# A change to a kernel

A Trainium2 kernel in Tile. Each change is traced through the code before it is run; then its result is given, and at the end why.

## The inputs

From the reference program:

~~~python
D_MODEL = 2048
BATCH = 1
SEQ = 512
DEPTH = 1
N_MIXERS = 2
GRID_W = 64
NA_HEADS = 16
NA_HEAD_DIM = D_MODEL // NA_HEADS
WIN_H = 8
WIN_W = 16
ML_PROJ_FACTOR = 2
ML_INNER = ML_PROJ_FACTOR * D_MODEL
ML_HEADS = 4
ML_HEAD_DIM = ML_INNER // ML_HEADS
ML_QKV_BLOCK = 4
ML_CONV_K = 4
ML_CHUNK = 64
MLP_HIDDEN = 4 * D_MODEL
RMS_EPS = 1e-6
LN_EPS = 1e-5
kernel_name = 'hybrid_natten_mlstm_encoder'
_drawn_inputs = setup_inputs
def setup_inputs(seed: int = 0) -> dict:
    key = jax.random.key(seed)
    ks = iter(jax.random.split(key, 32))
    nrm = lambda shape, s: jax.random.normal(next(ks), shape, jnp.float32) * s
    n_a = (DEPTH + N_MIXERS - 1) // N_MIXERS
    n_m = DEPTH // N_MIXERS
    D, I, NH = D_MODEL, ML_INNER, ML_HEADS
    f_bias = jnp.tile(jnp.linspace(3.0, 6.0, NH, dtype=jnp.float32), 2)
    return {
        'x': nrm((BATCH, SEQ, D), 1.0),
        'norm_mix': 1.0 + nrm((DEPTH, D), 0.02),
        'norm_mlp': 1.0 + nrm((DEPTH, D), 0.02),
        'na_w_qkv': nrm((n_a, D, 3 * D), D ** -0.5),
        'na_q_gain': 1.0 + nrm((n_a, NA_HEAD_DIM), 0.02),
        'na_k_gain': 1.0 + nrm((n_a, NA_HEAD_DIM), 0.02),
        'na_rel_bias': nrm((n_a, NA_HEADS, 2 * WIN_H - 1, 2 * WIN_W - 1), 0.1),
        'na_w_o': nrm((n_a, D, D), D ** -0.5),
        'ml_w_up': nrm((n_m, D, 2 * I), D ** -0.5),
        'ml_conv_w': nrm((n_m, ML_CONV_K, I), ML_CONV_K ** -0.5),
        'ml_conv_b': nrm((n_m, I), 0.02),
        'ml_w_q': nrm((n_m, I // ML_QKV_BLOCK, ML_QKV_BLOCK, ML_QKV_BLOCK), ML_QKV_BLOCK ** -0.5),
        'ml_w_k': nrm((n_m, I // ML_QKV_BLOCK, ML_QKV_BLOCK, ML_QKV_BLOCK), ML_QKV_BLOCK ** -0.5),
        'ml_w_v': nrm((n_m, I // ML_QKV_BLOCK, ML_QKV_BLOCK, ML_QKV_BLOCK), ML_QKV_BLOCK ** -0.5),
        'ml_w_ig': nrm((n_m, 3 * I, 2 * NH), (3 * I) ** -0.5),
        'ml_b_ig': nrm((n_m, 2 * NH), 0.1),
        'ml_w_fg': nrm((n_m, 3 * I, 2 * NH), (3 * I) ** -0.5),
        'ml_b_fg': f_bias[None, :] + nrm((n_m, 2 * NH), 0.1),
        'ml_out_norm': 1.0 + nrm((n_m, I), 0.02),
        'ml_skip': 1.0 + nrm((n_m, I), 0.02),
        'ml_w_down': nrm((n_m, I, D), I ** -0.5),
        'mlp_w1': nrm((DEPTH, D, MLP_HIDDEN), D ** -0.5),
        'mlp_w2': nrm((DEPTH, MLP_HIDDEN, D), MLP_HIDDEN ** -0.5),
    }
def setup_inputs(seed=0):
    import zlib
    import numpy as np
    out = dict(_drawn_inputs(seed))
    spreads = {}
    factors = {'norm_mix': 8.0,
     'norm_mlp': 8.889,
     'na_q_gain': 8.0,
     'na_k_gain': 8.0,
     'na_rel_bias': 3.809}
    for name, (base, spread) in spreads.items():
        noise = np.random.default_rng([zlib.crc32(name.encode()), seed]).standard_normal(out[name].shape)
        drawn = base * np.exp(spread * noise) if base else spread * noise
        out[name] = __import__('jax').numpy.asarray(drawn.astype(out[name].dtype))
    for name, factor in factors.items():
        out[name] = (out[name] * factor).astype(out[name].dtype)
    return out
~~~

## The kernel

This version passes the check below. Lines that stand in the diff are not repeated here, as marked.

~~~python
from contextlib import ExitStack
import numpy as np
import concourse.bass as bass
import concourse.tile as tile
from concourse import mybir
from concourse.masks import make_identity
from concourse._compat import with_exitstack
F32 = mybir.dt.float32
F32R = mybir.dt.float32r
AF = mybir.ActivationFunctionType
ALU = mybir.AluOpType
AX = mybir.AxisListType
P = 128
T = 512
D = 2048
KT = D // P
ROWS, COLS = 8, 64
HEADS = 16
WIN_W = 16
# ... lines 20 to 47 stand in the diff
    res = ctx.enter_context(tc.tile_pool(name="res", bufs=KT))
# ... lines 49 to 63 stand in the diff
    ones_r = {}
    for n in (P, D):
        tmp = ttile(f"ones_{n}")
        nc.vector.memset(tmp[:, :P], 1.0 / n)
        ones_r[n] = const.tile([P, P], F32R, name=f"ones_r_{n}")
# ... lines 69 to 102 stand in the diff
        side.append((pos[0] + lag, fn))
    def run_side(until):
        while True:
            due = sorted((s for s in side if s[0] <= until), key=lambda s: s[0])
            if not due:
                return
            for s in due:
# ... lines 110 to 408 stand in the diff
    }
    nc = bacc.Bacc("TRN2", target_bir_lowering=False, num_devices=1)
    arrays, args = {}, []
    for name, v in ins.items():
# ... lines 413 to 420 stand in the diff
~~~

## The check

Each version is built for the chip and then run in the instruction-level simulator with its race detector on. The run must end, and the outputs must be finite and agree with the reference within bounds. A version can fail by a data race, a semaphore race, a deadlock, NaN or inf, wrong values, a read of memory that it has not written, or a refusal by the build. The simulator fills memory that was never written with NaN and refuses most reads of bytes that still belong to an earlier tile. Tile gives a tile its slot at its first write; tiles of one tag take their slots in the order in which the code first writes them, while other ready work may be reordered; a deadlock over slots is found when the kernel is built. The race detector takes semaphore waits and drains, with what follows from them, as order. Queue order serves between TensorE's matmuls and transposes, except in the row-tile case below; on another engine it does not order a compute instruction's write after an earlier compute instruction's read, whatever the distance. It also counts as data races, when nothing orders them, two engines on one PSUM bank and 32-partition quadrant, reads included; two matmuls from different row tiles of one tiling mode into one bank and quadrant; and two Pool instructions in which different Q7 cores both read or both write the same 16 partitions, the cores being counted from each operand's start partition. A wait on an engine's compute instruction covers its earlier compute instructions. Most reads of SBUF or PSUM bytes last written under another tensor's name are refused, padding included.

## Change 1, to the kernel above

~~~diff
--- before.py
+++ after.py
@@ -20,28 +20,21 @@
 HID = 8192
 NCH = HID // D
 QB = 4
-CPB = COLS // QB
-NPC = 4
-KTP = KT // NPC
-BW = 48 * ROWS
+NG = D // T
 EPS = 1e-6
 SCALE = float(P) ** -0.5
 NEG = -3.0e38
-def window_masks():
-    def mask(block, first, width):
-        m = np.full((P, width * ROWS), NEG, np.float32)
-        for cl in range(CPB):
-            c0 = min(max(block * CPB + cl - WIN_W // 2, 0), COLS - WIN_W) - first
-            m[cl * ROWS:(cl + 1) * ROWS, c0 * ROWS:(c0 + WIN_W) * ROWS] = 0.0
-        return m
-    return np.concatenate([mask(0, 0, 32), mask(3, 32, 32)], axis=1), mask(1, 0, 48)
+KEYS = ((0, 3), (0, 1), (1, 2), (2, 3))
+REACH = ((0, 1), (1, 2), (2, 3), (3, 0))
+SPAN = ((0, 192, 64), (64, 320, 0), (192, 448, 0), (320, 512, 0))
 class Unit:
-    def __init__(self, name, src, act, done, early=False):
-        self.name, self.src, self.act, self.done, self.early = name, src, act, done, early
-        self.raw, self.parts, self.ps, self.piece = {}, {}, None, None
+    def __init__(self, name, src, act, done, kind):
+        self.name, self.src, self.act, self.done, self.kind = name, src, act, done, kind
+        self.n = KT // 4 if kind == "narrow" else KT
+        self.raw, self.parts, self.ps = {}, {}, None
+        self.load, self.before, self.after, self.lag = None, None, None, 0
 @with_exitstack
-def natten_mlp_kernel(ctx, tc, x, norm_mix, norm_mlp, w_qkv, q_gain, k_gain, bias, mask_ends, mask_inner,
-                      w_o, w1, w2, out):
+def natten_mlp_kernel(ctx, tc, x_t, gains, w_qkv, bias, w_o, w1, w2, out_t):
     nc = tc.nc
     const = ctx.enter_context(tc.tile_pool(name="const", bufs=1))
     act = ctx.enter_context(tc.tile_pool(name="act", bufs=KT))
@@ -49,15 +42,32 @@
     work = ctx.enter_context(tc.tile_pool(name="work", bufs=32))
     raw = ctx.enter_context(tc.tile_pool(name="raw", bufs=5))
     hl = ctx.enter_context(tc.tile_pool(name="hl", bufs=4))
-    small = ctx.enter_context(tc.tile_pool(name="small", bufs=4))
-    pmm = ctx.enter_context(tc.tile_pool(name="pmm", bufs=3, space=bass.MemoryType.PSUM))
-    pat = ctx.enter_context(tc.tile_pool(name="pat", bufs=5, space=bass.MemoryType.PSUM))
+    small = ctx.enter_context(tc.tile_pool(name="small", bufs=8))
+    psum = ctx.enter_context(tc.tile_pool(name="psum", bufs=8, space=bass.MemoryType.PSUM))
     def wtile(name, dt=F32):
         return work.tile([P, T], dt, tag="w", name=name)
     def bank(name):
-        return pat.tile([P, T], F32, tag="b", name=name)
+        return psum.tile([P, T], F32, tag="b", name=name)
     def ttile(name):
-        return small.tile([P, T], F32, tag="t", name=name, bufs=1)
+        return small.tile([P, T], F32, tag="t", name=name, bufs=2)
+    def pair(in_act, name):
+        if in_act:
+            return (act.tile([P, T], F32R, tag="h", name=f"{name}h"), act.tile([P, T], F32R, tag="l", name=f"{name}l"))
+        return wtile(f"{name}h", F32R), wtile(f"{name}l", F32R)
+    def split(src, name, in_act=False, gain=None):
+        h, l = pair(in_act, name)
+        if gain is None:
+            nc.scalar.activation(h, src, AF.Copy)
+            nc.vector.tensor_tensor(out=l, in0=src, in1=h.bitcast(F32), op=ALU.subtract)
+        else:
+            nc.scalar.activation(h, src, AF.Copy, scale=gain)
+            nc.vector.scalar_tensor_tensor(out=l, in0=src, scalar=gain, in1=h.bitcast(F32),
+                                           op0=ALU.mult, op1=ALU.subtract)
+        return h, l
+    gain = const.tile([P, 2 * KT + 2], F32, name="gain")
+    nc.scalar.dma_start(out=gain, in_=gains)
+    g_mix, g_mlp = gain[:, :KT], gain[:, KT:2 * KT]
+    g_q, g_k = gain[:, 2 * KT:2 * KT + 1], gain[:, 2 * KT + 1:]
     nc.scalar.preload_act_table_set("natural_log_exp_and_others")
     ident = const.tile([P, P], F32, name="ident")
     make_identity(nc, ident)
@@ -69,34 +79,6 @@
         nc.vector.tensor_copy(out=ones_r[n], in_=tmp[:, :P])
     eps = const.tile([P, 1], F32, name="eps")
     nc.vector.memset(eps, EPS)
-    g_mix = const.tile([P, KT], F32, name="g_mix")
-    g_mlp = const.tile([P, KT], F32, name="g_mlp")
-    g_q = const.tile([P, 1], F32, name="g_q")
-    g_k = const.tile([P, 1], F32, name="g_k")
-    for dst, src in ((g_mix, norm_mix), (g_q, q_gain), (g_k, k_gain), (g_mlp, norm_mlp)):
-        nc.gpsimd.dma_start(out=dst, in_=src.rearrange("(k p) -> p k", p=P))
-    x_v = x.rearrange("(r j c) d -> j c r d", r=ROWS, j=QB)
-    out_v = out.rearrange("(r j c) d -> j c r d", r=ROWS, j=QB)
-    def transposed(srcs, name):
-        ps = bank(name)
-        for j, s in enumerate(srcs):
-            nc.tensor.transpose(out=ps[:, j * P:(j + 1) * P], in_=s, identity=ident)
-        return ps
-    def pair(in_act, name):
-        if in_act:
-            return (act.tile([P, T], F32R, tag="h", name=f"{name}h"), act.tile([P, T], F32R, tag="l", name=f"{name}l"))
-        return wtile(f"{name}h", F32R), wtile(f"{name}l", F32R)
-    def split(src, name, in_act=False):
-        h, l = pair(in_act, name)
-        nc.scalar.activation(h, src, AF.Copy)
-        nc.vector.tensor_tensor(out=l, in0=src, in1=h.bitcast(F32), op=ALU.subtract)
-        return h, l
-    def split_gain(src, gain, name, in_act=False):
-        h, l = pair(in_act, name)
-        nc.scalar.activation(h, src, AF.Copy, scale=gain)
-        nc.vector.scalar_tensor_tensor(out=l, in0=src, scalar=gain, in1=h.bitcast(F32),
-                                       op0=ALU.mult, op1=ALU.subtract)
-        return h, l
     side = []
     pos = [0]
     def later(lag, fn):
@@ -110,299 +92,300 @@
                 side.remove(s)
                 s[1]()
     def load_raw(u, i):
-        if u.early:
-            t = work.tile([P, KTP, P], F32, tag="w", name=f"w_{u.name}_{i}")
-            nc.sync.dma_start(out=t, in_=u.src[i * KTP * P:(i + 1) * KTP * P].rearrange("(k p) n -> p k n", p=P))
-            u.raw[i] = t
-        elif i % 2 == 0:
-            t = raw.tile([P, 2 * KTP, P], F32, tag="raw", name=f"w_{u.name}_{i}")
-            nc.sync.dma_start(out=t, in_=u.src[i * KTP * P:(i + 2) * KTP * P].rearrange("(k p) n -> p k n", p=P))
-            u.raw[i], u.raw[i + 1] = t[:, :KTP], t[:, KTP:]
+        if i % 2:
+            return
+        t = raw.tile([P, 2, T], F32, tag="raw", name=f"w_{u.name}_{i}")
+        if u.load is not None and i == 0:
+            for m in range(2):
+                u.load(m)
+                nc.sync.dma_start(out=t[:, m], in_=u.src[m * P:(m + 1) * P])
+        elif u.kind != "narrow":
+            nc.sync.dma_start(out=t, in_=u.src[i * P:(i + 2) * P].rearrange("(k p) n -> p k n", p=P))
+        else:
+            nc.sync.dma_start(out=t.rearrange("p a (k n) -> p (a k) n", n=P),
+                              in_=u.src[i * T:(i + 2) * T].rearrange("(k p) n -> p k n", p=P))
+        if u.load is not None and i:
+            u.load(i)
+            u.load(i + 1)
+        u.raw[i], u.raw[i + 1] = t[:, 0], t[:, 1]
     def split_raw(u, i):
-        h = hl.tile([P, KTP, P], F32R, tag="wh", name=f"wh_{u.name}_{i}")
-        l = hl.tile([P, KTP, P], F32R, tag="wl", name=f"wl_{u.name}_{i}")
+        h = hl.tile([P, T], F32R, tag="wh", name=f"wh_{u.name}_{i}")
+        l = hl.tile([P, T], F32R, tag="wl", name=f"wl_{u.name}_{i}")
         s = u.raw.pop(i)
         nc.scalar.activation(h, s, AF.Copy)
         nc.vector.tensor_tensor(out=l, in0=s, in1=h.bitcast(F32), op=ALU.subtract)
         u.parts[i] = (h, l)
     def multiply(u, i):
         if u.ps is None:
-            u.ps = pmm.tile([P, T], F32, tag="mm", name=f"mm_{u.name}")
-        h, l = u.parts.pop(i)
-        for kk in range(KTP):
-            k = i * KTP + kk
+            u.ps = [bank(f"mm_{u.name}_{j}") for j in range(1 if u.kind == "narrow" else 4)]
+        wh, wl = u.parts.pop(i)
+        for n in range(4):
+            c = slice(n * P, (n + 1) * P)
+            k, ps = (4 * i + n, u.ps[0]) if u.kind == "narrow" else (i, u.ps[n])
             ah, al = u.act[k]
-            nc.tensor.matmul(out=u.ps, lhsT=h[:, kk, :], rhs=ah, start=(k == 0), stop=False)
-            nc.tensor.matmul(out=u.ps, lhsT=h[:, kk, :], rhs=al, start=False, stop=False)
-            nc.tensor.matmul(out=u.ps, lhsT=l[:, kk, :], rhs=ah, start=False, stop=(k == KT - 1))
+            if u.kind == "tokens":
+                ops = ((ah[:, c], wh), (ah[:, c], wl), (al[:, c], wh))
+            else:
+                ops = ((wh[:, c], ah), (wh[:, c], al), (wl[:, c], ah))
+            for m, (a, b) in enumerate(ops):
+                nc.tensor.matmul(out=ps, lhsT=a, rhs=b, start=(k == 0 and m == 0), stop=(k == KT - 1 and m == 2))
     def run(chunks):
-        AHEAD, LOAD = 3, 10
+        AHEAD, LOAD = 3, 9
         loaded = prepared = 0
-        for n, (u, i, before) in enumerate(chunks):
-            if before is not None:
-                before()
+        for n, (u, i) in enumerate(chunks):
             while loaded < min(n + LOAD + 1, len(chunks)):
-                load_raw(*chunks[loaded][:2])
+                load_raw(*chunks[loaded])
                 loaded += 1
+            if u.before is not None:
+                u.before(i)
             while prepared < min(n + AHEAD + 1, len(chunks)):
-                split_raw(*chunks[prepared][:2])
+                split_raw(*chunks[prepared])
                 prepared += 1
             multiply(u, i)
             pos[0] += 1
-            if u.piece is not None:
-                u.piece(i)
-            if i == NPC - 1 and u.early:
-                later(0, lambda u=u: u.done(u.ps))
-            elif i == NPC - 1:
+            if u.after is not None:
+                u.after(i)
+            if i == u.n - 1 and u.lag:
+                later(u.lag, lambda u=u: u.done(u.ps))
+            elif i == u.n - 1:
                 u.done(u.ps)
             run_side(pos[0])
-    def rsqrt_mean(sq, n, name, r, then, lag=2, in_act=False):
-        sh, sl = split(sq, f"sq_{name}", in_act)
-        def sums():
+    rstd = const.tile([P, T], F32, name="rstd")
+    def inverse_rms(sq, n, name, then, lag=2, in_act=False):
+        sh, sl = split(sq, f"{name}s", in_act)
+        def finish():
             ms = bank(f"ms_{name}")
             nc.tensor.matmul(out=ms, lhsT=ones_r[n], rhs=sh, start=True, stop=False)
             nc.tensor.matmul(out=ms, lhsT=ones_r[n], rhs=sl, start=False, stop=True)
-            y = act.tile([P, T], F32, tag="h", name=f"y_{name}") if in_act else wtile(f"y_{name}")
+            if in_act:
+                y, r = (act.tile([P, T], F32, tag=t, name=f"{name}{t}") for t in "hl")
+            else:
+                y, r = wtile(f"{name}y"), wtile(f"{name}n")
             nc.scalar.activation(y, ms, AF.Ln, bias=eps)
             nc.scalar.activation(y, y, AF.Exp, scale=-0.5)
             nc.vector.scalar_tensor_tensor(out=r, in0=y, scalar=-0.5, in1=y, op0=ALU.mult, op1=ALU.mult)
             nc.vector.scalar_tensor_tensor(out=r, in0=ms, scalar=eps, in1=r, op0=ALU.add, op1=ALU.mult)
             nc.vector.scalar_tensor_tensor(out=r, in0=r, scalar=1.5, in1=y, op0=ALU.add, op1=ALU.mult)
-            if then is not None:
-                then()
-        later(lag, sums)
-    xa = []
-    sqa = const.tile([P, T], F32, name="sqa")
-    rstd = const.tile([P, T], F32, tag="rstd", name="rstd")
-    def add_squares(k, src, sq):
-        nc.scalar.activation(sqa if k == 0 else sq, src, AF.Square)
+            then(y, r)
+        later(lag, finish)
+    xa, xt = [], {}
+    sq_sum = const.tile([P, T], F32, name="sq_sum")
+    r_mix = const.tile([P, QB], F32, name="r_mix")
+    def load_x(k):
+        xt[k] = wtile(f"x_{k}")
+        nc.sync.dma_start(out=xt[k], in_=x_t[k * P:(k + 1) * P])
+    def enter_x(k):
+        xa.append(split(xt[k], f"x{k}", in_act=True, gain=g_mix[:, k:k + 1]))
+    def add_square(k, total, src, sq):
+        nc.scalar.activation(sq if k else total, src, AF.Square)
         if k:
-            nc.gpsimd.tensor_tensor(out=sqa, in0=sqa, in1=sq, op=ALU.add)
-    xt = {}
-    def load_x(n):
+            nc.gpsimd.tensor_tensor(out=total, in0=total, in1=sq, op=ALU.add)
+    def keep_rstd(y, r):
+        nc.scalar.activation(rstd, r, AF.Copy)
+        ps = bank("r_mix")
         for j in range(QB):
-            xt[n, j] = wtile(f"x_{n}_{j}")
-            nc.scalar.dma_start(out=xt[n, j], in_=x_v[j, :, :, n * T:(n + 1) * T])
-    def enter_x(n):
-        def go():
-            for m in range(KTP):
-                k = n * KTP + m
-                ps = transposed([xt[n, j][:, m * P:(m + 1) * P] for j in range(QB)], f"xt_{k}")
-                xa.append(split_gain(ps, g_mix[:, k:k + 1], f"x{k}", in_act=True))
-                add_squares(k, ps, wtile(f"xsq_{k}") if k else None)
-            if n == 3:
-                rsqrt_mean(sqa, D, "x", rstd, None)
-        return go
-    masks = [wtile("mask_ends"), wtile("mask_inner")]
+            nc.tensor.transpose(out=ps[:, j * P:(j + 1) * P], in_=r[:, j * P:(j + 1) * P], identity=ident)
+        nc.vector.tensor_copy(out=r_mix, in_=ps[:, ::P])
+    oa = [None] * HEADS
+    heads_out = []
+    vs = {}
     bts = {}
+    def enter_heads(h0, h1):
+        for h in range(h0, h1):
+            oa[h] = split(heads_out[h], f"oa_{h}", in_act=True)
     def load_bias(h):
         if h < HEADS:
             bts[h] = wtile(f"bt_{h}")
-            nc.gpsimd.dma_start(out=bts[h][:, :BW], in_=bias[h])
-    oa = [None] * HEADS
+            nc.sync.dma_start(out=bts[h], in_=bias[h])
+    def v_done(g):
+        def done(ps):
+            vs[g] = [split(ps[j], f"v{g}_{j}", gain=r_mix[:, j:j + 1]) for j in range(QB)]
+        return done
     class Head:
         def __init__(self, h):
             self.h = h
-        def qk_done(self, which, gain):
+            self.p = {}
+        def normed(self, which, gain, then=None):
             def done(ps):
                 name = f"{which}{self.h}"
                 q = wtile(f"{name}r")
-                nc.vector.tensor_tensor(out=q, in0=ps, in1=rstd, op=ALU.mult)
+                nc.vector.tensor_tensor(out=q, in0=ps[0], in1=rstd, op=ALU.mult)
                 sq = wtile(f"{name}s")
                 nc.scalar.activation(sq, q, AF.Square)
-                r = wtile(f"{name}n")
-                def then():
-                    nc.vector.scalar_tensor_tensor(out=r, in0=q, scalar=gain, in1=r, op0=ALU.mult, op1=ALU.mult)
-                    setattr(self, which, split(r, name))
-                rsqrt_mean(sq, P, name, r, then)
+                def norm(y, r):
+                    cut = 64 if which == "q" else 0
+                    for dst, src in ((slice(cut, T), slice(0, T - cut)), (slice(0, cut), slice(T - cut, T))):
+                        if src.start < T:
+                            nc.vector.scalar_tensor_tensor(out=y[:, dst], in0=q[:, src], scalar=gain, in1=r[:, src],
+                                                           op0=ALU.mult, op1=ALU.mult)
+                    setattr(self, which, split(y, name))
+                inverse_rms(sq, P, name, norm)
+                if then is not None:
+                    then()
             return done
-        def v_done(self, ps):
+        def attend(self):
+            load_bias(self.h + 1)
+            later(3, lambda: self.scores(0))
+            later(4, lambda: self.scores(1))
+            later(6, self.transposed)
+            later(8, self.mix)
+        def scores(self, n):
             h = self.h
-            self.vt = wtile(f"vt_{h}")
-            nc.vector.tensor_tensor(out=self.vt, in0=ps, in1=rstd, op=ALU.mult)
-            self.bm = [wtile(f"bm_{h}_{i}") for i in range(2)]
-            bt = bts.pop(h)
-            me, mi = masks
-            nc.vector.tensor_tensor(out=self.bm[0][:, :256], in0=me[:, :256], in1=bt[:, 128:384], op=ALU.add)
-            nc.vector.tensor_tensor(out=self.bm[0][:, 256:], in0=me[:, 256:], in1=bt[:, 0:256], op=ALU.add)
-            nc.vector.tensor_tensor(out=self.bm[1][:, :BW], in0=mi[:, :BW], in1=bt[:, :BW], op=ALU.add)
-            load_bias(h + 1)
-            self.p = {}
-            later(1, self.values)
-            later(1, lambda: self.scores(0, ((0, 0, 256, 0), (3, 256, 256, 256))))
-            later(2, lambda: self.scores(1, ((1, 0, 384, 0),)))
-            later(3, lambda: self.scores(2, ((2, 128, 384, 0),)))
-            later(6, self.probabilities)
-            later(8, self.mix)
-        def values(self):
-            pv = transposed([self.vt[:, j * P:(j + 1) * P] for j in range(QB)], f"pv_{self.h}")
-            self.v = split(pv, f"v{self.h}")
-        def scores(self, n, blocks):
-            h, width = self.h, sum(w for _, _, w, _ in blocks)
             s = bank(f"s_{h}_{n}")
-            for b, k0, w, o in blocks:
-                q, k = ([z[:, b * P:(b + 1) * P] for z in self.q], [z[:, k0:k0 + w] for z in self.k])
-                nc.tensor.matmul(out=s[:, o:o + w], lhsT=q[0], rhs=k[0], start=True, stop=False)
-                nc.tensor.matmul(out=s[:, o:o + w], lhsT=q[0], rhs=k[1], start=False, stop=False)
-                nc.tensor.matmul(out=s[:, o:o + w], lhsT=q[1], rhs=k[0], start=False, stop=True)
-            m = len(blocks)
+            for i in range(2):
+                b = 2 * n + i
+                q = [z[:, b * P:(b + 1) * P] for z in self.q]
+                if b == 0:
+                    k = [z.rearrange("p (n m) -> p n m", m=P)[:, 0::3, :] for z in self.k]
+                else:
+                    k = [z[:, (b - 1) * P:(b + 1) * P] for z in self.k]
+                o = s[:, i * 256:(i + 1) * 256]
+                nc.tensor.matmul(out=o, lhsT=q[0], rhs=k[0], start=True, stop=False)
+                nc.tensor.matmul(out=o, lhsT=q[0], rhs=k[1], start=False, stop=False)
+                nc.tensor.matmul(out=o, lhsT=q[1], rhs=k[0], start=False, stop=True)
             t = wtile(f"t_{h}_{n}")
-            nc.vector.scalar_tensor_tensor(out=t[:, :width], in0=s[:, :width], scalar=SCALE,
-                                           in1=self.bm[min(n, 1)][:, :width], op0=ALU.mult, op1=ALU.add)
-            st = small.tile([P, 6], F32, tag="st", name=f"st_{h}_{n}", bufs=8)
-            nc.vector.tensor_reduce(out=st[:, 0:m], in_=t[:, :width].rearrange("p (b k) -> p b k", b=m),
-                                    axis=AX.X, op=ALU.max, negate=True)
-            for i, (_, _, w, o) in enumerate(blocks):
-                nc.scalar.activation(t[:, o:o + w], t[:, o:o + w], AF.Exp, bias=st[:, i:i + 1],
-                                     accum_out=st[:, 2 + i:3 + i])
-            nc.vector.reciprocal(out=st[:, 4:4 + m], in_=st[:, 2:2 + m])
-            for i, (b, _, w, o) in enumerate(blocks):
-                nc.vector.tensor_scalar(out=t[:, o:o + w], in0=t[:, o:o + w], scalar1=st[:, 4 + i:5 + i],
-                                        scalar2=None, op0=ALU.mult)
-                self.p[b] = t[:, o:o + w]
-        def probabilities(self):
+            halves = [t[:, i * 256:(i + 1) * 256] for i in range(2)]
+            if n == 0:
+                nc.vector.scalar_tensor_tensor(out=t, in0=s, scalar=SCALE, in1=bts[h], op0=ALU.mult, op1=ALU.add)
+            else:
+                bt = bts.pop(h)
+                for i in range(2):
+                    nc.vector.scalar_tensor_tensor(out=halves[i], in0=s[:, i * 256:(i + 1) * 256], scalar=SCALE,
+                                                   in1=bt[:, 256:], op0=ALU.mult, op1=ALU.add)
+            st = small.tile([P, 6], F32, tag="st", name=f"st_{h}_{n}")
+            nc.vector.tensor_reduce(out=st[:, 0:2], in_=t.rearrange("p (b k) -> p b k", b=2), axis=AX.X, op=ALU.max,
+                                    negate=True)
+            for i in range(2):
+                nc.scalar.activation(halves[i], halves[i], AF.Exp, bias=st[:, i:i + 1], accum_out=st[:, 2 + i:3 + i])
+            nc.vector.reciprocal(out=st[:, 4:6], in_=st[:, 2:4])
+            for i in range(2):
+                nc.vector.tensor_scalar(out=halves[i], in0=halves[i], scalar1=st[:, 4 + i:5 + i], scalar2=None,
+                                        op0=ALU.mult)
+                self.p[2 * n + i] = halves[i]
+        def transposed(self):
             h, p = self.h, self.p
-            tiles = ((1, (0, 1, 2)), (2, (1, 2, 3)), (0, (0, 1)), (3, (2, 3)))
-            first = (0, 0, 1, 2)
             self.pt = []
-            ps = None
-            for n, blocks in tiles:
-                if n != 3:
-                    ps, o = bank(f"pt_{h}_{n}"), 0
-                o0 = o
-                for b in blocks:
-                    k = (n - first[b]) * P
-                    nc.tensor.transpose(out=ps[:, o:o + P], in_=p[b][:, k:k + P], identity=ident)
-                    o += P
-                self.pt.append((n, blocks[0] * P, o0, o))
-                if n != 0:
-                    ph = wtile(f"ph_{h}_{n}", F32R)
-                    pl = wtile(f"pl_{h}_{n}", F32R)
-                    nc.scalar.activation(ph[:, :o], ps[:, :o], AF.Copy)
-                    nc.vector.tensor_tensor(out=pl[:, :o], in0=ps[:, :o], in1=ph[:, :o].bitcast(F32), op=ALU.subtract)
-                    if n == 3:
-                        self.pt[2] += (ph, pl)
-                    self.pt[-1] += (ph, pl)
+            for n in range(2):
+                ps = bank(f"pt_{h}_{n}")
+                for i in range(2):
+                    tile_ = 2 * n + i
+                    for m, b in enumerate(REACH[tile_]):
+                        key = KEYS[b].index(tile_) * P
+                        nc.tensor.transpose(out=ps[:, (2 * i + m) * P:(2 * i + m + 1) * P], in_=p[b][:, key:key + P],
+                                            identity=ident)
+                ph, pl = split(ps, f"p{h}_{n}")
+                self.pt += [(ph[:, :256], pl[:, :256]), (ph[:, 256:], pl[:, 256:])]
         def mix(self):
             h = self.h
             o = bank(f"o_{h}")
-            vh, vl = self.v
-            for i, (n, q0, o0, o1, ph, pl) in enumerate(self.pt):
-                dst = o[:, q0:q0 + o1 - o0]
-                vs = slice(n * P, (n + 1) * P)
-                last = i == len(self.pt) - 1
-                nc.tensor.matmul(out=dst, lhsT=vh[:, vs], rhs=ph[:, o0:o1], start=(i == 0), stop=False, skip_group_check=True)
-                nc.tensor.matmul(out=dst, lhsT=vh[:, vs], rhs=pl[:, o0:o1], start=False, stop=False, skip_group_check=True)
-                nc.tensor.matmul(out=dst, lhsT=vl[:, vs], rhs=ph[:, o0:o1], start=False, stop=last, skip_group_check=True)
+            c = slice((h % 4) * P, (h % 4 + 1) * P)
+            for n, (ph, pl) in enumerate(self.pt):
+                vh, vl = (z[:, c] for z in vs[h // 4][n])
+                q0, q1, off = SPAN[n]
+                ph, pl, dst = ph[:, off:off + q1 - q0], pl[:, off:off + q1 - q0], o[:, q0:q1]
+                for m, (a, b) in enumerate(((vh, ph), (vh, pl), (vl, ph))):
+                    nc.tensor.matmul(out=dst, lhsT=a, rhs=b, start=(n + m == 0), stop=(n == 3 and m == 2),
+                                     skip_group_check=True)
             r = res.tile([P, T], F32, tag="r", name=f"at_{h}")
             nc.scalar.activation(r, o, AF.Copy)
             heads_out.append(r)
             if h == HEADS - 1:
                 enter_heads(h, HEADS)
-    heads_out = []
-    def enter_heads(h0, h1):
-        for h in range(h0, h1):
-            oa[h] = split(heads_out[h], f"oa_{h}", in_act=True)
-    head_units = []
-    for h in range(HEADS):
-        hd = Head(h)
-        early = h == 0
-        head_units.append([
-            Unit(f"q{h}", w_qkv[:, h * P:(h + 1) * P], xa, hd.qk_done("q", g_q), early),
-            Unit(f"k{h}", w_qkv[:, D + h * P:D + (h + 1) * P], xa, hd.qk_done("k", g_k), early),
-            Unit(f"v{h}", w_qkv[:, 2 * D + h * P:2 * D + (h + 1) * P], xa, hd.v_done, early),
-        ])
-    head_units[-1][2].piece = lambda i: enter_heads(i * KTP, min((i + 1) * KTP, HEADS - 1))
-    xb, acc, xr = [], [], {}
-    def o_done(f):
+    units = []
+    for g in range(NG):
+        u = Unit(f"v{g}", w_qkv[:, 2 * D + g * T:2 * D + (g + 1) * T], xa, v_done(g), "tokens")
+        units.append(u)
+        for h in range(4 * g, 4 * g + 4):
+            hd = Head(h)
+            units.append(Unit(f"q{h}", w_qkv[:, h * P:(h + 1) * P], xa, hd.normed("q", g_q), "narrow"))
+            units.append(Unit(f"k{h}", w_qkv[:, D + h * P:D + (h + 1) * P], xa, hd.normed("k", g_k, hd.attend), "narrow"))
+    def enter_ahead(i):
+        for k in ((0, 1) if i == 0 else (i + 1,) if i + 1 < KT else ()):
+            enter_x(k)
+        if i == KT // 2:
+            load_bias(0)
+    def squares(i):
+        add_square(i, sq_sum, xt[i], xt[i])
+        if i == KT - 1:
+            inverse_rms(sq_sum, D, "x", keep_rstd, lag=1)
+    units[0].after = squares
+    units[0].load, units[0].lag = load_x, 2
+    units[0].before = enter_ahead
+    units[-1].after = lambda i: later(1, lambda: enter_heads(4 * i, min(4 * i + 4, HEADS - 1)))
+    acc, xb = [], []
+    def load_residual(g):
+        def before(i):
+            if i == 0:
+                for f in range(4 * g, 4 * g + 4):
+                    acc.append(res.tile([P, T], F32, tag="r", name=f"acc_{f}"))
+                    nc.sync.dma_start(out=acc[f], in_=x_t[f * P:(f + 1) * P])
+        return before
+    def o_done(g):
         def done(ps):
-            px = transposed([xr[f][:, j * P:(j + 1) * P] for j in range(QB)], f"px_{f}")
-            t = ttile(f"xt_{f}")
-            nc.scalar.activation(t, px, AF.Copy)
-            a = res.tile([P, T], F32, tag="r", name=f"acc_{f}")
-            nc.vector.tensor_tensor(out=a, in0=ps, in1=t, op=ALU.add)
-            xb.append(split_gain(a, g_mlp[:, f:f + 1], f"a{f}"))
-            add_squares(f, a, ttile(f"asq_{f}") if f else None)
-            acc.append(a)
-            if f == KT - 1:
-                rsqrt_mean(sqa, D, "a", rstd2, None, lag=3, in_act=True)
+            for f in range(4 * g, 4 * g + 4):
+                nc.vector.tensor_tensor(out=acc[f], in0=ps[f % 4], in1=acc[f], op=ALU.add)
+                xb.append(split(acc[f], f"a{f}", gain=g_mlp[:, f:f + 1]))
+                add_square(f, sq_sum, acc[f], ttile(f"asq_{f}") if f else None)
+            if g == NG - 1:
+                inverse_rms(sq_sum, D, "a", keep_rstd2, lag=3, in_act=True)
         return done
-    rstd2 = rstd
-    def load_xr(f):
-        def go():
-            xr[f] = raw.tile([P, T], F32, tag="xr", name=f"xr_{f}", bufs=1)
-            for j in range(QB):
-                nc.sync.dma_start(out=xr[f][:, j * P:(j + 1) * P], in_=x_v[j, :, :, f * P:(f + 1) * P])
-        return go
-    o_units = [Unit(f"o{f}", w_o[:, f * P:(f + 1) * P], oa, o_done(f)) for f in range(KT)]
+    def keep_rstd2(y, r):
+        nc.scalar.activation(rstd, r, AF.Copy)
+    for g in range(NG):
+        u = Unit(f"o{g}", w_o[:, g * T:(g + 1) * T], oa, o_done(g), "wide")
+        u.before = load_residual(g)
+        units.append(u)
     ha = {}
-    def h_done(c, n):
+    def h_done(c):
         def done(ps):
-            z = ttile(f"z_{c}_{n}")
-            nc.vector.scalar_tensor_tensor(out=z, in0=ps, scalar=0.0, in1=rstd2, op0=ALU.max, op1=ALU.mult)
-            nc.scalar.activation(z, z, AF.Square)
-            ha[c].append(split(z, f"ha_{c}_{n}", in_act=True))
+            for s in ps:
+                z = ttile(f"z_{c}_{len(ha[c])}")
+                nc.vector.scalar_tensor_tensor(out=z, in0=s, scalar=0.0, in1=rstd, op0=ALU.max, op1=ALU.mult)
+                nc.scalar.activation(z, z, AF.Square)
+                ha[c].append(split(z, f"ha_{c}_{len(ha[c])}", in_act=True))
         return done
-    def y_done(c, f):
+    def y_done(c, f0):
         def done(ps):
-            nc.vector.tensor_tensor(out=acc[f], in0=acc[f], in1=ps, op=ALU.add)
-            if c < NCH - 1:
-                return
-            py = transposed([acc[f][:, j * P:(j + 1) * P] for j in range(QB)], f"py_{f}")
-            y = ttile(f"y_{f}")
-            nc.scalar.activation(y, py, AF.Copy)
-            for j in range(QB):
-                nc.scalar.dma_start(out=out_v[j, :, :, f * P:(f + 1) * P], in_=y[:, j * P:(j + 1) * P])
+            for f, s in enumerate(ps, f0):
+                nc.vector.tensor_tensor(out=acc[f], in0=acc[f], in1=s, op=ALU.add)
+                if c == NCH - 1:
+                    nc.sync.dma_start(out=out_t[f * P:(f + 1) * P], in_=acc[f])
         return done
-    mlp_units = []
     for c in range(NCH):
         ha[c] = []
-        for n in range(KT):
-            col = (c * KT + n) * P
-            mlp_units.append(Unit(f"h{c}_{n}", w1[:, col:col + P], xb, h_done(c, n)))
-        for f in range(KT):
-            mlp_units.append(Unit(f"y{c}_{f}", w2[c * D:(c + 1) * D, f * P:(f + 1) * P], ha[c], y_done(c, f)))
-    for n in range(4):
-        load_x(n)
-    chunks = []
-    for i in range(NPC):
-        for n, u in enumerate(head_units[0]):
-            before = enter_x(0) if i + n == 0 else enter_x(i + 1) if n == 1 and i < NPC - 1 else None
-            chunks.append((u, i, before))
-    for us in head_units[1:]:
-        chunks += [(u, i, None) for u in us for i in range(NPC)]
-    chunks += [(u, i, None) for u in o_units[:3] for i in range(NPC - 1)]
-    for f, u in enumerate(o_units):
-        chunks += [(u, i, load_xr(f) if i == NPC - 1 else None) for i in range(NPC - 1 if f < 3 else 0, NPC)]
-    chunks += [(u, i, None) for u in mlp_units for i in range(NPC)]
-    nc.gpsimd.dma_start(out=masks[0], in_=mask_ends)
-    nc.gpsimd.dma_start(out=masks[1][:, :BW], in_=mask_inner)
-    load_bias(0)
-    run(chunks)
+        for g in range(NG):
+            col = c * D + g * T
+            units.append(Unit(f"h{c}_{g}", w1[:, col:col + T], xb, h_done(c), "wide"))
+        rows = slice(c * D, (c + 1) * D)
+        for g in range(NG):
+            if c == NCH - 1 and g == NG - 1:
+                for f in range(4 * g, 4 * g + 4):
+                    units.append(Unit(f"y{c}_{g}_{f}", w2[rows, f * P:(f + 1) * P], ha[c], y_done(c, f), "narrow"))
+            else:
+                units.append(Unit(f"y{c}_{g}", w2[rows, g * T:(g + 1) * T], ha[c], y_done(c, 4 * g), "wide"))
+    run([(u, i) for u in units for i in range(u.n)])
     run_side(1 << 30)
 def kernel(**inputs):
     import concourse.bacc as bacc
     from concourse.bass_utils import run_bass_kernel_spmd
     a = {k: np.asarray(v) for k, v in inputs.items()}
     rb = a["na_rel_bias"][0]
-    wide = np.zeros((HEADS, rb.shape[1], 63), np.float32)
-    wide[:, :, 16:47] = rb
-    cl = np.arange(CPB)[:, None, None, None]
-    r = np.arange(ROWS)[None, :, None, None]
-    u = np.arange(48)[None, None, :, None]
-    i = np.arange(ROWS)[None, None, None, :]
-    bias = wide[:, i - r + 7 + 0 * u + 0 * cl, u - cl + 15 + 0 * r + 0 * i].reshape(HEADS, P, BW)
-    mask_ends, mask_inner = window_masks()
+    bias = np.full((HEADS, P, 2 * 2 * P), NEG, np.float32)
+    r = np.arange(ROWS)[:, None, None]
+    i = np.arange(ROWS)[None, None, :]
+    u = np.arange(WIN_W)[None, :, None]
+    for cl in range(WIN_W):
+        rows = slice(cl * ROWS, (cl + 1) * ROWS)
+        first, off = (u - cl + 7, P) if cl < 8 else (u - (cl - 8) + 15, 0)
+        bias[:, rows, off:off + P] = rb[:, i - r + 7 + 0 * u, first + 0 * (i + r)].reshape(HEADS, ROWS, P)
+        off = 2 * P + cl * ROWS
+        bias[:, rows, off:off + P] = rb[:, i - r + 7 + 0 * u, u + 7 + 0 * (i + r)].reshape(HEADS, ROWS, P)
     ins = {
-        "x": a["x"].reshape(T, D),
-        "norm_mix": a["norm_mix"].reshape(D),
-        "norm_mlp": a["norm_mlp"].reshape(D),
+        "x_t": a["x"].reshape(ROWS, COLS, D).transpose(2, 1, 0).reshape(D, T),
+        "gains": np.concatenate([a["norm_mix"].reshape(KT, P), a["norm_mlp"].reshape(KT, P),
+                                 a["na_q_gain"].reshape(1, P), a["na_k_gain"].reshape(1, P)]).T,
         "w_qkv": a["na_w_qkv"][0],
-        "q_gain": a["na_q_gain"].reshape(P),
-        "k_gain": a["na_k_gain"].reshape(P),
         "bias": bias,
-        "mask_ends": mask_ends,
-        "mask_inner": mask_inner,
         "w_o": a["na_w_o"][0],
         "w1": a["mlp_w1"][0],
         "w2": a["mlp_w2"][0],
@@ -413,8 +396,9 @@
         v = np.ascontiguousarray(v)
         arrays[f"in_{name}"] = v
         args.append(nc.dram_tensor(f"in_{name}", v.shape, mybir.dt.from_np(v.dtype), kind="ExternalInput").ap())
-    out = nc.dram_tensor("out_0", (T, D), F32, kind="ExternalOutput").ap()
+    out = nc.dram_tensor("out_0", (D, T), F32, kind="ExternalOutput").ap()
     with tile.TileContext(nc) as tc:
         natten_mlp_kernel(tc, *args, out)
     res = run_bass_kernel_spmd(nc, [arrays], core_ids=[0])
-    return res.results[0]["out_0"].reshape(a["x"].shape)
+    y = res.results[0]["out_0"].reshape(D, COLS, ROWS).transpose(2, 1, 0)
+    return np.ascontiguousarray(y).reshape(a["x"].shape)
~~~

### Trace

1. Hunks in order.
- Constants and `Unit`: masks go; `KEYS`, `REACH`, `SPAN` and unit kinds come.
- Pools: `pmm` (3) and `pat` (5) merge into `psum` (8 banks, tag "b"); tag "t" gets 2 slots; one `gain` tile [128,34].
- Removed: gain DMAs, `transposed`, x and out views.
- `load_raw`, `multiply`, `run`: raw tiles [128,2,512]; tokens and wide units hold 4 banks; `LOAD` 9.
- `inverse_rms`, `load_x`, `squares`, `keep_rstd`: x arrives transposed; new `r_mix` [128,4].
- `Head`: q rotated by 64, 256 keys a block, V from tokens units.
- o, h and most y units go wide; `acc` is loaded by DMA into tag "r".
- Host: new bias layout, `x_t`, `out_t`.

2. Do the bias indices stay in rb's (15,31)? Rows i-r+7 give 0..14. For cl<8, u-cl+7 gives 0..22; for cl≥8, u-(cl-8)+15 gives 8..30. The largest off is 256+120, ending at 504.

3. Does the rotation match? Token = c·8+r. `y[:, 64:512]` takes `q[:, 0:448]`, `y[:, 0:64]` takes `q[:, 448:512]`; for k the second slice has `src.start` = 512 and is skipped. Block 0 holds columns 56..63 then 0..7, with key tiles (0,3).
- cl<8: column 56+cl, window 48..63 = tile 3 at off 128; offset 48+u-56-cl+15 = u-cl+7.
- cl≥8: window 0..15 at off 0, offset u-(cl-8)+15.
- Block b≥1: column 16b-8+cl, window start 16b-16+cl, which is cl columns into tiles (b-1,b); offset u+7.
All agree with the host code. The b=0 operand `[:, 0::3, :]` steps 384 elements within a row and gives 256 columns.

4. `mix`: rotated position p is token p-64 mod 512. Tile 0 holds blocks (0,1); off 64 takes p 64..255, tokens 0..191. Tile 1 takes p 128..383, tokens 64..319; tile 2 tokens 192..447; tile 3 takes block 3 (320..447) then p 0..63 (448..511), 192 wide. Dropped halves carry NEG bias, so zero probability. The Trainium skill, "PSUM — Partial Sum Buffer", states that the first matmul clears the whole bank's bits and later ones overwrite where clear. So 192..319, 320..447 and 448..511 overwrite at first touch, and all 512 columns are written before `activation(r, o, AF.Copy)`. In `scores` the second `start=True` comes after group 0's last matmul; its data remain.

5. V: `lhsT=ah[:, c]`, `rhs=wh` puts tokens on partitions. `ps[:, ::P]` picks column 0 of each transposed block, the rstd of token j·128+p. Is `r_mix` written before `v_done(0)`? At i=15 pos=16: `inverse_rms` lag 1 runs at 17, done with lag 2 at 18. q0 ends at pos 20, after `rstd` is written at 17.

6. `xa` readiness: `enter_ahead(0)` enters 0 and 1, trip i enters i+1, before `multiply`. `load_x` runs up to 9 ahead. In `squares`, `add_square(i, sq_sum, xt[i], xt[i])` squares `xt[i]` in place after its split reads, a write after read on one tile that Tile orders; for i=0 the output is `sq_sum`.

7. Head timeline, k ending at pos p: k's `finish` p+2, scores p+3 and p+4, transposed p+6, mix p+8. `bts[h+1]` is loaded at `attend(h)`; `bts[0]` at i=8.

8. PSUM slots. At pos 17: v0 4, q0 1, `ms` 1, `r_mix` 1, total 7; v0's banks free at 18. During v(g): 4 banks, plus in turn the k bank, `ms`, two `s`, two `pt` and `o`, each released by reads that depend only on earlier work. Wide after wide: 4+4=8; `ms_a` at lag 3 takes a bank of o3, whose readers in `o_done` were traced earlier. No cycle forms.

9. Tag "w" (32 slots). v0: about 11 x tiles live. Around v1's end: head 3's mix runs at p+8, inside v1, so `vs[0]` (8 tiles) is free before `vs[1]`. Per head at worst: vs 8, q pair 2, k r/s/pair/y/n 6 plus pair 2, bt 2, t 2, previous p pairs 4, next q 6: 32 if all lived together. They do not: the previous p pairs die at p, k's temporaries at p+2. Peak stays under 30. `xb` needs all 32 by o3's done; `vs[3]` and head 15 die at p+8 inside o0, and the last `inverse_rms` uses `in_act=True`.

10. Tags "h","l" (16 each). `enter_heads` for k15 chunk i runs one chunk later: oa 0..3 need slots of xa 0..3, last read in chunk 0. Chunk 3 (pos p) schedules p+1: `enter_heads(12,15)` needs `heads_out[14]`, appended at mix 14 = (p-8)+8 = p, so present. oa[15] is set at mix 15, p+8; o0 reads oa[k] at trip k after pos p+k, so oa[12] at p+12 and oa[15] at p+15. At o3's done all oa are read; `as` pair, y, r take 2 slots a tag and die at `keep_rstd2` (lag 3), long before h0_0's done at +16, which reads the new `rstd`. ha[c+1] follows ha[c]'s last reads in y units.

11. Tag "r" (16 slots): can `load_residual(0)` deadlock? At o0, i=0 (pos p), at_0..14 are written and their splits traced for 0..11; at_12..14 at p+1. acc_0..3 are the 16th to 19th tiles and need at_0..2 released, which the splits at p-2 do. at_15 is the 20th, acc_4..7 follow, and all at are released by p+8. The total of 16 acc fits. For its slots the sync DMA waits on splits that need k15 chunk 0's matmuls, whose weights were loaded earlier.

12. Raw slots: at trip n loads reach n+9, splits (traced after) reached n+2. At n=1 chunk 10 is loaded, tile six; tile (0,1) is split already at n=0. Live tiles (2,3)..(10,11) are 5. For odd n: (n+3.. n+10) plus (n+1,n+2), 5. A narrow unit has n=4, loads at i=0,2 of 1024 rows each, `(a k)`=8 groups; `wh[:, c]` is k-tile 4i+n. Unit lengths are even, so pairs never straddle.

13. PSUM engines: `split(ps[j], gain=...)` reads one bank from ScalarE then VectorE, ordered through `h`; one PSUM tensor input each. `add_square` on GpSimd touches SBUF tiles starting at partition 0. x DMAs into F32 tiles do not cast; the `gain` row of 136 bytes is contiguous.

14. SBUF per partition in KiB: act 64 (32+32), res 32, work 64, raw 20, hl 16, "t" 4, `rstd` and `sq_sum` 4: 204. In bytes 208,896; ident 512, two ones 1,024, eps 32, gain 160, `r_mix` 32, st 8×32=256: 210,912. The Trainium skill, "SBUF — State Buffer", gives about 208 KiB usable, 212,992. The old version held raw 20 plus xr 2 plus "t" 2, the same 24 KiB as raw 20 plus "t" 4, so growth is about 128 bytes of st.

15. Output: `y_done` narrow gets `ps` as a one-bank list, `enumerate(ps, f0)` adds to acc[f]; the store follows the add. The host inverts the layout.

16. Weighing: no fault was followed to a failure. The riskiest new access is the `acc` DMA into tag "r" at o0, closed by `later(1, lambda: enter_heads(...))` releasing at_0..2 first; slot pressure on "w" comes next. The forecast is a pass.

Verdict before the run: it passes the check (chance of passing: 77 in 100).

### Result

The version passed the check.

## Why change 1 passed

A near version read memory that it had not written, or went out of bounds:

~~~text
RuntimeError: Attempt to read data for sbuf tensor r_mix_99 (id: 15) accessed memory that's uninitialized
~~~

From that version to this one:

~~~diff
--- before.py
+++ after.py
@@ -33,5 +33,5 @@
         self.n = KT // 4 if kind == "narrow" else KT
         self.raw, self.parts, self.ps = {}, {}, None
-        self.load, self.before, self.after = None, None, None
+        self.load, self.before, self.after, self.lag = None, None, None, 0
 @with_exitstack
 def natten_mlp_kernel(ctx, tc, x_t, gains, w_qkv, bias, w_o, w1, w2, out_t):
@@ -146,5 +146,7 @@
             if u.after is not None:
                 u.after(i)
-            if i == u.n - 1:
+            if i == u.n - 1 and u.lag:
+                later(u.lag, lambda u=u: u.done(u.ps))
+            elif i == u.n - 1:
                 u.done(u.ps)
             run_side(pos[0])
@@ -308,5 +310,5 @@
             inverse_rms(sq_sum, D, "x", keep_rstd, lag=1)
     units[0].after = squares
-    units[0].load = load_x
+    units[0].load, units[0].lag = load_x, 2
     units[0].before = enter_ahead
     units[-1].after = lambda i: later(1, lambda: enter_heads(4 * i, min(4 * i + 4, HEADS - 1)))
~~~

The fragile place is the first read of `r_mix`, the per-token scale of V. Only `keep_rstd` writes it: `nc.vector.tensor_copy(out=r_mix, in_=ps[:, ::P])`. On unit v0's last chunk (i=15) `pos[0]` becomes 16, and `squares` calls `inverse_rms(sq_sum, D, "x", keep_rstd, lag=1)`, which queues `finish` for pos 17. `v_done(0)` reads `gain=r_mix[:, j:j + 1]`.

Here `units[0].load, units[0].lag = load_x, 2` sends that unit through `later(u.lag, lambda u=u: u.done(u.ps))`. The read is then traced at pos 18, one chunk after the write.

The near version has no lag, so `u.done(u.ps)` runs at pos 16, before `keep_rstd` is traced. Its message names `r_mix_99` as uninitialized. It does not name the reader; that is likely the `activation(h, src, AF.Copy, scale=gain)` in `split` under `v_done(0)`.

The deciding rule comes from the code and the message: trace order follows `pos` and the lags, a read traced before a tile's first write has no writer to wait on, and the simulator refuses most such reads, that of `r_mix` included. Later groups v1 to v3 need no lag, as `r_mix` is written by then. On a chip the near version would likely scale V of heads 0 to 3 by stale bytes (not run).

The trace in hindsight. The forecast was right. Step 5 decided it: `r_mix` written at pos 17, read at 18. Step 16 ranked the `acc` DMA riskiest instead.

False steps:
- Step 6, "up to 9 ahead": `u.load(i + 1)` makes it 10 on odd trips.
- Step 12, "(2,3)..(10,11) are 5" and "For odd n ... 5": trip 0 splits chunks 0..3, so 4 tiles are live; 5 occurs only at trip 0.
- Step 14, "growth is about 128 bytes of st": the old `st` already had `bufs=8`, so it grows by 0.

Step 9's peak was an estimate. The accepted build settles the slot pressure on "w", "r" and "b", and the SBUF fit.

To carry over. Where a change defers the write of a new tile through a lagged callback such as `later`, count the position at which the write is traced and that of each first reader, including a `done` called directly on the same trip.
